# Start-up scheduling of the first projection block: extra PE warm-up matmuls, a longer hand-ordered span, early squares for block 2, and new pacing of the modulation rows and normalisation steps

A Trainium2 kernel in Tile, reviewed for correctness before it was run.

## The reference

~~~python
import jax, jax.numpy as jnp
from jax import lax
import numpy as np
D_MODEL = 1024
BATCH = 1
SEQ = 2048
DEPTH = 1
EPS = 1e-6
N_HEADS_ATT = 8
N_KV_HEADS = 2
HEAD_DIM_ATT = 64
GROUP_SIZE = N_HEADS_ATT // N_KV_HEADS
WINDOW = 128
BLOCK = 128
N_HEADS_M = 4
HEAD_DIM_M = 128
CHUNK = 128
CONV_WIDTH = 3
ATT_Q = N_HEADS_ATT * HEAD_DIM_ATT
ATT_KV = N_KV_HEADS * HEAD_DIM_ATT
M_W = N_HEADS_M * HEAD_DIM_M
MIX_WIDTH = ATT_Q + M_W
N_GATES = 4 * N_HEADS_M
IN_SIZES = [ATT_Q, ATT_KV, ATT_KV, M_W, M_W, M_W, M_W, N_GATES]
IN_COLS = int(sum(IN_SIZES))
IN_SPLITS = [int(s) for s in np.cumsum(IN_SIZES)[:-1]]
D_FF = ((8 * D_MODEL // 3 + 255) // 256) * 256
N_MOD = 6
kernel_name = "hymba_style_attn_mlstm_encoder_layer"
def rms_norm(x, g):
    xf = x.astype(jnp.float32)
    out = xf * lax.rsqrt(jnp.mean(xf * xf, axis=-1, keepdims=True) + EPS)
    return (out * g.astype(jnp.float32)).astype(x.dtype)
def centred_dwconv(u, w, b):
    k = w.shape[0]
    pad = k // 2
    s = u.shape[1]
    up = jnp.pad(u, ((0, 0), (pad, pad), (0, 0)))
    out = up[:, 0:s] * w[0]
    for j in range(1, k):
        out = out + up[:, j:j + s] * w[j]
    return out + b
def banded_attention(q, k, v, sink):
    b, s, _, hd = q.shape
    nb = s // BLOCK
    qb = q.astype(jnp.float32).reshape(b, nb, BLOCK, N_KV_HEADS, GROUP_SIZE, hd)
    def key_blocks(t):
        tp = jnp.pad(t.astype(jnp.float32), ((0, 0), (BLOCK, BLOCK), (0, 0), (0, 0)))
        tp = tp.reshape(b, nb + 2, BLOCK, N_KV_HEADS, hd)
        return jnp.concatenate([tp[:, :-2], tp[:, 1:-1], tp[:, 2:]], axis=2)
    kb = key_blocks(k)
    vb = key_blocks(v)
    scores = jnp.einsum('bnqkgd,bnskd->bnkgqs', qb, kb) * (hd ** -0.5)
    qpos = jnp.arange(nb)[:, None] * BLOCK + jnp.arange(BLOCK)[None, :]
    kpos = jnp.arange(nb)[:, None] * BLOCK - BLOCK + jnp.arange(3 * BLOCK)[None]
    dist = jnp.abs(kpos[:, None, :] - qpos[:, :, None])
    valid = (dist <= WINDOW) & (kpos >= 0)[:, None, :] & (kpos < s)[:, None, :]
    slopes = 2.0 ** (-8.0 * (jnp.arange(N_HEADS_ATT, dtype=jnp.float32) + 1.0) / N_HEADS_ATT)
    slopes = slopes.reshape(N_KV_HEADS, GROUP_SIZE)
    logits = scores - slopes[None, None, :, :, None, None] * dist[None, :, None, None].astype(jnp.float32)
    logits = jnp.where(valid[None, :, None, None], logits, -jnp.inf)
    sink_l = sink.astype(jnp.float32).reshape(N_KV_HEADS, GROUP_SIZE)[None, None, :, :, None]
    mx = jnp.maximum(jnp.max(logits, axis=-1), sink_l)
    p = jnp.exp(logits - mx[..., None])
    den = jnp.sum(p, axis=-1) + jnp.exp(sink_l - mx)
    p = p / den[..., None]
    out = jnp.einsum('bnkgqs,bnskd->bnqkgd', p, vb)
    return out.reshape(b, s, N_HEADS_ATT * hd)
def mlstm_chunkwise(q, k, v, i_pre, f_pre):
    b, s, h, d = q.shape
    nc = s // CHUNK
    def blocks(t):
        t = t.reshape((b, nc, CHUNK, h) + t.shape[3:])
        return jnp.moveaxis(t, 3, 2)
    qc = blocks(q) * (d ** -0.5)
    kc = blocks(k)
    vc = blocks(v)
    ig = blocks(i_pre)
    logf = blocks(jax.nn.log_sigmoid(f_pre))
    bcum = jnp.cumsum(logf, axis=-1)
    b_last = bcum[..., -1]
    a = b_last[..., None] - bcum + ig
    a_max = jnp.max(a, axis=-1)
    w = jnp.exp(a - a_max[..., None])
    kv_c = jnp.einsum('bchs,bchsk,bchsv->bchkv', w, kc, vc)
    n_c = jnp.einsum('bchs,bchsk->bchk', w, kc)
    def step(carry, inp):
        c_st, n_st, m_st = carry
        bl, am, kv, nn = inp
        m_new = jnp.maximum(bl + m_st, am)
        decay = jnp.exp(bl + m_st - m_new)
        inj = jnp.exp(am - m_new)
        c_new = decay[..., None, None] * c_st + inj[..., None, None] * kv
        n_new = decay[..., None] * n_st + inj[..., None] * nn
        return (c_new, n_new, m_new), (c_st, n_st, m_st)
    init = (jnp.zeros((b, h, d, d), jnp.float32),
            jnp.zeros((b, h, d), jnp.float32),
            jnp.zeros((b, h), jnp.float32))
    xs = (jnp.moveaxis(b_last, 1, 0), jnp.moveaxis(a_max, 1, 0),
          jnp.moveaxis(kv_c, 1, 0), jnp.moveaxis(n_c, 1, 0))
    _, (c_prev, n_prev, m_prev) = lax.scan(step, init, xs)
    c_prev = jnp.moveaxis(c_prev, 0, 1)
    n_prev = jnp.moveaxis(n_prev, 0, 1)
    m_prev = jnp.moveaxis(m_prev, 0, 1)
    tril = jnp.tril(jnp.ones((CHUNK, CHUNK), dtype=bool))
    dlog = bcum[..., :, None] - bcum[..., None, :] + ig[..., None, :]
    dlog = jnp.where(tril, dlog, -jnp.inf)
    g = bcum + m_prev[..., None]
    m_t = jnp.maximum(g, jnp.max(dlog, axis=-1))
    dw = jnp.exp(dlog - m_t[..., None])
    sc = jnp.einsum('bchtd,bchsd->bchts', qc, kc) * dw
    inter = jnp.exp(g - m_t)
    num = (jnp.einsum('bchts,bchsv->bchtv', sc, vc)
           + inter[..., None] * jnp.einsum('bchtk,bchkv->bchtv', qc, c_prev))
    den = jnp.sum(sc, axis=-1) + inter * jnp.einsum('bchtk,bchk->bcht', qc, n_prev)
    hout = num / jnp.maximum(jnp.abs(den), jnp.exp(-m_t))[..., None]
    return jnp.moveaxis(hout, 2, 3).reshape(b, s, h, d)
def hybrid_layer(x, c, w_mod, b_mod, g_norm1, w_in, conv_w, conv_b, b_gates, sink,
                 g_attn_out, g_mlstm_out, w_out, g_norm2, w_ffn_in, w_ffn_out):
    b, s, _ = x.shape
    mod = jax.nn.silu(c) @ w_mod + b_mod
    shift1, scale1, gate1, shift2, scale2, gate2 = [m[:, None, :] for m in jnp.split(mod, N_MOD, axis=-1)]
    hmix = rms_norm(x, g_norm1) * (1.0 + scale1) + shift1
    proj = hmix @ w_in
    q_a, k_a, v_a, q_m, k_m, v_m, o_m, gates = jnp.split(proj, IN_SPLITS, axis=-1)
    att = banded_attention(q_a.reshape(b, s, N_HEADS_ATT, HEAD_DIM_ATT),
                           k_a.reshape(b, s, N_KV_HEADS, HEAD_DIM_ATT),
                           v_a.reshape(b, s, N_KV_HEADS, HEAD_DIM_ATT), sink)
    att = rms_norm(att, g_attn_out).astype(x.dtype)
    qk = jax.nn.silu(centred_dwconv(jnp.concatenate([q_m, k_m], axis=-1), conv_w, conv_b))
    q_m, k_m = jnp.split(qk, 2, axis=-1)
    gates = gates.astype(jnp.float32) + b_gates.astype(jnp.float32)
    i_f, f_f, i_b, f_b = jnp.split(gates, 4, axis=-1)
    qm = q_m.astype(jnp.float32).reshape(b, s, N_HEADS_M, HEAD_DIM_M)
    km = k_m.astype(jnp.float32).reshape(b, s, N_HEADS_M, HEAD_DIM_M)
    vm = v_m.astype(jnp.float32).reshape(b, s, N_HEADS_M, HEAD_DIM_M)
    flip = lambda t: jnp.flip(t, axis=1)
    h_fwd = mlstm_chunkwise(qm, km, vm, i_f, f_f)
    h_bwd = flip(mlstm_chunkwise(flip(qm), flip(km), flip(vm), flip(i_b), flip(f_b)))
    h_m = rms_norm(h_fwd + h_bwd, g_mlstm_out.reshape(N_HEADS_M, HEAD_DIM_M))
    h_m = (jax.nn.sigmoid(o_m.astype(jnp.float32)) * h_m.reshape(b, s, M_W)).astype(x.dtype)
    mix = jnp.concatenate([att, h_m], axis=-1) @ w_out
    x = x + gate1 * mix
    hff = rms_norm(x, g_norm2) * (1.0 + scale2) + shift2
    gte, up = jnp.split(hff @ w_ffn_in, 2, axis=-1)
    ff = (jax.nn.silu(gte) * up) @ w_ffn_out
    return x + gate2 * ff
def setup_inputs(seed: int = 0) -> dict:
    key = jax.random.key(seed)
    ks = jax.random.split(key, 20)
    nrm = lambda k, shape, scale: jax.random.normal(k, shape, jnp.float32) * scale
    gain = lambda k, shape: 1.0 + 0.02 * jax.random.normal(k, shape, jnp.float32)
    fb = jnp.linspace(3.0, 6.0, N_HEADS_M, dtype=jnp.float32)
    b_gates = jnp.concatenate([
        nrm(ks[8], (DEPTH, N_HEADS_M), 0.1),
        fb + nrm(ks[9], (DEPTH, N_HEADS_M), 0.1),
        nrm(ks[10], (DEPTH, N_HEADS_M), 0.1),
        fb + nrm(ks[11], (DEPTH, N_HEADS_M), 0.1),
    ], axis=-1)
    return {
        "x": nrm(ks[0], (BATCH, SEQ, D_MODEL), 1.0),
        "c": nrm(ks[1], (BATCH, D_MODEL), 1.0),
        "w_mod": nrm(ks[2], (DEPTH, D_MODEL, N_MOD * D_MODEL), D_MODEL ** -0.5),
        "b_mod": nrm(ks[3], (DEPTH, N_MOD * D_MODEL), 0.02),
        "g_norm1": gain(ks[4], (DEPTH, D_MODEL)),
        "w_in": nrm(ks[5], (DEPTH, D_MODEL, IN_COLS), D_MODEL ** -0.5),
        "conv_w": nrm(ks[6], (DEPTH, CONV_WIDTH, 2 * M_W), CONV_WIDTH ** -0.5),
        "conv_b": nrm(ks[7], (DEPTH, 2 * M_W), 0.02),
        "b_gates": b_gates,
        "sink": nrm(ks[12], (DEPTH, N_HEADS_ATT), 0.5),
        "g_attn_out": gain(ks[13], (DEPTH, ATT_Q)),
        "g_mlstm_out": gain(ks[14], (DEPTH, M_W)),
        "w_out": nrm(ks[15], (DEPTH, MIX_WIDTH, D_MODEL), MIX_WIDTH ** -0.5),
        "g_norm2": gain(ks[16], (DEPTH, D_MODEL)),
        "w_ffn_in": nrm(ks[17], (DEPTH, D_MODEL, 2 * D_FF), D_MODEL ** -0.5),
        "w_ffn_out": nrm(ks[18], (DEPTH, D_FF, D_MODEL), D_FF ** -0.5),
        "g_final": gain(ks[19], (D_MODEL,)),
    }
def reference(x, c, w_mod, b_mod, g_norm1, w_in, conv_w, conv_b, b_gates, sink,
              g_attn_out, g_mlstm_out, w_out, g_norm2, w_ffn_in, w_ffn_out, g_final):
    for l in range(DEPTH):
        x = hybrid_layer(x, c, w_mod[l], b_mod[l], g_norm1[l], w_in[l], conv_w[l], conv_b[l],
                         b_gates[l], sink[l], g_attn_out[l], g_mlstm_out[l], w_out[l],
                         g_norm2[l], w_ffn_in[l], w_ffn_out[l])
    return rms_norm(x, g_final)
_drawn_inputs = setup_inputs
def setup_inputs(seed=0):
    import zlib
    import numpy as np
    out = dict(_drawn_inputs(seed))
    spreads = {}
    factors = {'g_norm1': 6.535,
     'conv_b': 200.0,
     'sink': 8.0,
     'g_attn_out': 63.798,
     'g_mlstm_out': 100.645,
     'g_norm2': 13.715,
     'g_final': 22.283}
    for name, (base, spread) in spreads.items():
        noise = np.random.default_rng([zlib.crc32(name.encode()), seed]).standard_normal(out[name].shape)
        drawn = base * np.exp(spread * noise) if base else spread * noise
        out[name] = __import__('jax').numpy.asarray(drawn.astype(out[name].dtype))
    for name, factor in factors.items():
        out[name] = (out[name] * factor).astype(out[name].dtype)
    return out
~~~

## The kernel before

This version passed the check below.

Parts that the change does not touch are left out, as marked.

~~~python
import math
from collections import deque
from contextlib import ExitStack
from itertools import chain, islice
import concourse.bass as bass
import concourse.tile as tile
from concourse import mybir
from concourse.masks import make_identity
from concourse._compat import with_exitstack
F32 = mybir.dt.float32
F32R = mybir.dt.float32r
BF16 = mybir.dt.bfloat16
I32 = mybir.dt.int32
AF = mybir.ActivationFunctionType
ALU = mybir.AluOpType
MUL, ADD, SUB, MAX, MIN = ALU.mult, ALU.add, ALU.subtract, ALU.max, ALU.min
PSUM = bass.MemoryType.PSUM
DRAM = bass.MemoryType.DRAM
P = 128
T = 2048
D = 1024
KT = D // P
NT = T // P
NB = T // 512
DFF = 2816
HA, KV, HD = 8, 2, 64
HM = 4
EPS = 1e-6
NEG = -1e30
C_QA, C_KA, C_VA, C_QM, C_KM, C_VM, C_OM, C_G = 0, 512, 640, 768, 1280, 1792, 2304, 2816
# ... lines 31 to 35 left out
):
# ... lines 37 to 41 left out
    cp = ctx.enter_context(tc.tile_pool(name="const", bufs=1))
    dp = ctx.enter_context(tc.tile_pool(name="dram", bufs=1, space=DRAM))
    pp = ctx.enter_context(tc.tile_pool(name="psum", bufs=2, space=PSUM))
    def bank(tag, name):
        return pp.tile([P, 512], F32, tag=tag, name=name, bufs={"g": 2, "a": 2, "b": 1, "c": 2, "d": 1}[tag])
# ... lines 47 to 50 left out
    vst_d = dp.tile([T, KV, 2, HD], F32, name="vst_d")
    vaug_d = dp.tile([T, HM, 129], F32, name="vaug_d")
    qk_d = dp.tile([2, HM, NB, P, 512], F32, name="qk_d")
    qst_d = dp.tile([HA, P, T], F32, name="qst_d")
    kst_d = dp.tile([KV, 2, P, T], F32, name="kst_d")
    mxa_d = dp.tile([NT, 512, P], F32, name="mxa_d")
    mxm_d = dp.tile([HM, NT, P, P], F32, name="mxm_d")
    og_d = dp.tile([NT, HM, P, P], F32, name="og_d")
    x1_d = dp.tile([T, D], F32, name="x1_d")
    bc_d = dp.tile([HM, NT, 4, P], F32, name="bc_d")
    gate_d = dp.tile([2, D], F32, name="gate_d")
    hop_d = dp.tile([2, 7, 4, P, 512], F32, name="hop_d")
    wo_d = dp.tile([7, 4, P, 512], F32, name="wo_d")
    a_d = dp.tile([7, DFF // P // 2, P, 2, 512], F32, name="a_d")
    ident = cp.tile([P, P], F32, name="ident")
    make_identity(nc, ident)
    ones_r = cp.tile([P, P], F32R, name="ones_r")
    dve.memset(ones_r.bitcast(F32), 1.0)
    ones = ones_r.bitcast(F32)
    cols = cp.tile([P, 112], F32, name="cols")
    sc_col = cp.tile([P, KT], F32, name="sc_col")
    mod = cp.tile([P, 6, KT], F32, name="mod")
    gs1 = cp.tile([P, KT], F32, name="gs1")
    gs2 = cp.tile([P, KT], F32, name="gs2")
    cvw = cp.tile([P, 3, KT], F32, name="cvw")
    cvb = cp.tile([P, KT], F32, name="cvb")
    gml = cp.tile([P, HM], F32, name="gml")
    O_G1, O_BM, O_G2, O_CB, O_CW, O_GA, O_GM, N_A, N_B = 0, 8, 56, 64, 72, 96, 100, 56, 48
    def rsqrt(pl, v, n, d, tag, bufs=2):
        vv, hh, yi, a = (pl.tile([P, n], dt, tag=tag + i, name=tag + i, bufs=bufs)
# ... lines 81 to 107 left out
    hp = ctx.enter_context(tc.tile_pool(name="big", bufs=1, side="left"))
    def big(i, name, shape=(P, 2, 512), dt=F32R):
        return hp.tile(list(shape), dt, tag=f"big{i}", name=name)
# ... lines 111 to 116 left out
    def squares(pl, xt):
        ssq = pl.tile([P, 4], F32, tag="ssq", name="ssq")
        for i in range(4):
            jk = pl.tile([P, D], BF16, tag="junk", name="junk", bufs=1)
            act.activation(jk, xt[i], AF.Square, accum_out=ssq[:, i:i + 1])
        return ssq
    def scaled(xt, r, on_act=False):
        for i in range(4):
# ... lines 125 to 133 left out
    def turn0(k):
        ps = bank("bd"[k % 2], "trn")
        for i in range(4):
            pe.transpose(ps[:, i * P:(i + 1) * P], xts[0][i][:, k * P:(k + 1) * P], ident)
        return ps
    def operand0(k, ps):
        t = s1.tile([P, 512], F32, tag="ntmp", name="ntmp", bufs=2)
# ... lines 141 to 143 left out
    def turned_split(pl, xt, k, gs, shift, dst):
        t = pl.tile([P, 512], F32, tag="ntmp", name="ntmp", bufs=2)
# ... lines 146 to 162 left out
    class ModSum:
        def __init__(self, m, z, tag):
            self.m, self.z, self.tag, self.ps = m, z, tag, None
            self.acc = s1.tile([P, 512], F32, tag="macc", name="macc")
# ... lines 167 to 192 left out
    def cols_steps(c0):
        pl, i = wslots[0]
        wslots.rotate(-1)
        r = pl.tile([P, D], F32, tag="wraw", name="wraw", bufs=1)
# ... lines 197 to 199 left out
        hi = pl.tile([P, D], F32R, tag=f"w{i}h", name="whi", bufs=1)
        lo = pl.tile([P, D], F32R, tag=f"w{i}l", name="wlo", bufs=1)
# ... lines 202 to 207 left out
    maskb = cp.tile([P, 2, P], F32, name="maskb")
    s1 = xs.enter_context(tc.tile_pool(name="sx", bufs=2, side="left", reuse_waits="tile"))
    with tc.tile_pool(name="sw", bufs=2, side="right", reuse_waits="tile") as sw:
        hand, pre = ExitStack(), ExitStack()
        others = {getattr(mybir.EngineType, e) for e in ("DVE", "Activation", "Pool", "SP")}
        hand.enter_context(tc.manual_schedule(engines={mybir.EngineType.PE}))
        pre.enter_context(tc.manual_schedule(engines=others))
        c8 = s1.tile([8, P], F32, name="c8", bufs=1)
        rows = [s1.tile([n, P], F32, name="rows", bufs=1) for n in (N_A, N_B)]
# ... lines 217 to 219 left out
        def load_x(n):
            r = []
            for i in range(4):
                t = (big(20 + 4 * n + i, "xt", (P, D), F32) if n in (1, 2) else
                     s1.tile([P, D], F32, tag="x4", name="xt", bufs=4))
                sp.dma_start(t, x[(4 * n + i) * P:(4 * n + i + 1) * P, :])
                r.append(t)
            return r
        xts = [load_x(0)]
        wm = {(m, 0): load_mod(m, 0) for m in (1, 0)}
        ps = bank("a", "colps")
        pe.transpose(ps[:, :KT], c8, ident[:KT, :KT])
        cc8 = s1.tile([P, KT], F32, name="cc8", bufs=1)
        th = s1.tile([P, KT], F32, name="th", bufs=1)
# ... lines 234 to 249 left out
        bg = sw.tile([P, 16], F32, name="bg", bufs=1)
        act.dma_start(bg, b_gates[0].partition_broadcast(P))
        NA, NV = 272, 384
        wh = sw.tile([P, KT, NA + NV], F32R, name="wnh", bufs=1)
        wl = sw.tile([P, KT, NA + NV], F32R, name="wnl", bufs=1)
        BD = (slice(0, 4), slice(4, 8))
# ... lines 256 to 275 left out
        def square1(ssq, xt, i):
            jk = s1.tile([P, D], BF16, tag="junk", name="junk", bufs=1)
            act.activation(jk, xt[i], AF.Square, accum_out=ssq[:, i:i + 1])
        def norm1(n, xt, ssq=None):
            hT.append(Kt(n, f"hT{n}"))
            scaled(xt, rsqrt(s1, squares(s1, xt) if ssq is None else ssq, 4, D, "rs"))
            yield True
            for k in range(KT):
                turned_split(s1, xt, k, gs1, mod[:, 0, :], hT[n])
                yield True
        wrow = deque(["big16", "big17", "big18", "big20"])
        def mod_row(m):
            for z in range(2):
                acc = sw.tile([P, 512], F32, tag="macc", name="macc", bufs=1)
                if m in (2, 5):
                    br = (s1 if m == 2 else wp).tile([1, 512], F32, tag="mrow" if m == 2 else "oth", name="brow", bufs=1)
                    sp.dma_start(br, b_mod[:, m * D + z * 512:m * D + (z + 1) * 512])
                for k in range(0, KT, 2):
                    w = (hp if "b" in wrow[0] else sw if "m" in wrow[0] else wp).tile([P, 2, 512], F32, tag=wrow[0], name="wmod", bufs=1)
# ... lines 295 to 302 left out
                if m in (2, 5):
                    hi = sw.tile([P, 512], F32R, tag="macch", name="macch", bufs=1)
                    lo = sw.tile([P, 512], F32R, tag="maccl", name="maccl", bufs=1)
# ... lines 306 to 314 left out
                    ps = bank("c", "modps")
                    column_sums(ps, acc, ones, True, True)
                    mod_bias(m, z, ps)
                yield True
        def nat_mm(n, i, pa, pv, ks):
            for o, cs in ((pa[:, :NA], slice(0, NA)), (pv[:, :NV], slice(NA, NA + NV))):
                for k in ks:
                    lh, ll = (hT[n](s, k, slice(i * P, (i + 1) * P)) for s in (0, 1))
                    mm3(o, lh, ll, wh[:, k, cs], wl[:, k, cs], k == 0, k == KT - 1)
                    yield True
        wn = [load_nat(0)]
        wm[1, 1] = load_mod(1, 1)
        wm[0, 1] = load_mod(0, 1)
        wn.append(load_nat(1))
        xts += [load_x(1), load_x(2)]
        for src, o, n in ((g_norm2, O_G2, 8), (conv_b, O_CB, 8), (conv_w[0], O_CW, 24), (g_attn_out, O_GA, 4), (g_mlstm_out, O_GM, 4)):
            sp.dma_start(rows[1][o - N_A:o - N_A + n, :], src.rearrange("o (a b) -> (o a) b", b=P))
        hT.append(Kt(0, "hT0"))
        ssq = squares(s1, xts[0])
        r = rsqrt(s1, ssq, 4, D, "rs")
        s10, s00 = ModSum(1, 0, "c"), ModSum(0, 0, "c")
        def warm(n, tag):
            ps = bank(tag, "warm")
            for _ in range(n):
                pe.matmul(ps[:, :P], ones, ones, start=True, stop=True)
        warm(18, "g")
        s10.pe(0, 1, 3, 5)
        s10.dve(2, 4, 6)
        s10.pe(7)
        scaled(xts[0], r, True)
        s10.total()
        s00.dve(0)
        s10.bias()
        s00.pe(1, 3)
        t0, t1 = turn0(0), turn0(1)
        s00.dve(2, 4, 5, 6)
        s00.pe(7)
        s00.total()
        warm(4, "g")
        nat_hi(0, -1)
        nat_hi(0, 0)
        s00.bias()
        scales(0)
        nat_lo(0, -1)
        nat_lo(0, 0)
        ops = {i: (bank("gga"[i], "pa"), bank("acc"[i], "pv")) for i in range(3)}
        def products0(k, turned=None):
            r = None
            parts = [(ops[i][m][:, :w], slice(i * P, (i + 1) * P), slice(o, o + w))
                     for i in range(3) for m, w, o in ((0, NA, 0), (1, NV, NA))]
            for n, (o, ts, cs) in enumerate(parts):
                pe.matmul(o, hT[0](0, k, ts), wh[:, k, cs], start=k == 0, stop=False)
                pe.matmul(o, hT[0](0, k, ts), wl[:, k, cs], start=False, stop=False)
                if n == 1 and turned:
                    r = turn0(turned)
            for o, ts, cs in parts:
                pe.matmul(o, hT[0](1, k, ts), wh[:, k, cs], start=False, stop=False)
            return r
        s11, s01 = ModSum(1, 1, "b"), ModSum(0, 1, "d")
        for k in range(4):
            operand0(k, t0)
            if k:
                nat_hi(0, k)
                nat_lo(0, k)
            t0, t1 = t1, products0(k, k + 2 if k < 2 else None)
            if k:
                s11.dve(*((0, 1, 2), (3,), (4, 5, 6))[k - 1])
            if k == 2:
                s11.pe(7)
        s11.total()
        s01.dve(*range(6))
        s11.bias()
        s01.pe(6, 7)
        t0 = turn0(4)
        ssq1 = s1.tile([P, 4], F32, tag="ssq", name="ssq")
        for i in range(-1, 2):
            nat_hi(1, i)
        for i in range(-1, 2):
            nat_lo(1, i)
        s01.total()
        for i in range(2):
            square1(ssq1, xts[1], i)
        s01.bias()
        scales(1)
        t1 = turn0(5)
        for k in range(4, KT):
            operand0(k, t0)
            if k > 5:
                nat_hi(1, k - 4)
                nat_lo(1, k - 4)
            if k < 6:
                t0, t1 = t1, products0(k, k + 2)
            else:
                t0 = t1
            if k in (5, 7):
                square1(ssq1, xts[1], (k - 1) // 2)
        pre.close()
        gn = cp.tile([P, 2, 2, HM, NT], F32, name="gn")
        bgv = bg.rearrange("p (d y h) -> p y d h", d=2, y=2)
        vecs = chain(mod_row(2), mod_row(3))
        VECS = {2.5: 1, 4: 2, 5.5: 2, 7: 2, 8.5: 1, 9: 1, 11: 2, 12.5: 2, 14: 2}
        EVERY = ((0, 0, 0, 0), (8, 8, 8, 8), (0, 2, 0, 0), (0, 0, 0, 0))
        for n in range(NB):
            if n + 1 < NB:
                nrm = norm1(n + 1, xts[n + 1], None if n else ssq1)
                next(nrm)
            if n == 0:
                xts.append(load_x(3))
            if n == 1:
                wrow = deque(["big24", "big25", "big26", "big27"])
                columns_of(1, N_A, N_B)
                dve.tensor_scalar(cvw, cols[:, O_CW:O_CW + 24].rearrange("p (j k) -> p j k", j=3), 0.5, None, MUL)
                dve.tensor_scalar(cvb, cols[:, O_CB:O_CB + KT], 0.5, None, MUL)
                dve.tensor_scalar(gml, cols[:, O_GM:O_GM + HM], 0.5, None, MUL)
            if n + 1 == NB:
                w_first = proj_cols(C_KM)
            for i in range(4):
                tt = 4 * n + i
                if tt < 3:
                    pa, pv = ops[i]
                else:
                    pa, pv = bank("g", "pa"), bank("a", "pv")
                ev = EVERY[n][i]
                for j, _ in enumerate(nat_mm(n, i, pa, pv, range(6 if tt < 3 else 0, KT))):
                    if ev and j % ev == ev - 1 or tt == 3 and j >= KT:
                        next(nrm, None)
                    if j == KT:
                        deque(islice(vecs, VECS.get(tt - 0.5, 0)), 0)
                if tt == 9:
                    deque(nrm, 0)
                    wrow = deque(["w1h", "w1l", "wm0", "wm1"])
                    xs.close()
                    wp = ctx.enter_context(tc.tile_pool(name="w", bufs=1, side="left", reuse_waits="tile"))
                    wslots.extend([(wp, 0), (wp, 1)])
                    vecs = chain(mod_row(4), mod_row(5))
                vs = sw.tile([P, KV, 2, HD], F32R, tag="vs", name="vs", bufs=1)
                va = sw.tile([P, HM, 129], F32, tag="va", name="va")
                pav = pa[:, :128].rearrange("p (k d) -> p k d", k=KV)
                act.activation(vs[:, :, 0, :], pav, AF.Copy)
                dve.tensor_tensor(vs[:, :, 1, :], pav, vs[:, :, 0, :].bitcast(F32), SUB)
                dve.tensor_tensor(gn[:, :, :, :, tt], pa[:, 128:144].rearrange("p (d y h) -> p y d h", d=2, y=2), bgv, ADD)
                act.activation(va[:, 0, :128], pa[:, 144:272], AF.Copy)
                act.activation(va[:, 1:, :128], pv[:, :384].rearrange("p (h d) -> p h d", d=128), AF.Copy)
                pool.memset(va[:, :, 128:129], 1.0)
                deque(islice(vecs, VECS.get(tt, 0)), 0)
                sp.dma_start(vst_d[tt * P:(tt + 1) * P], vs.bitcast(F32))
                sp.dma_start(vaug_d[tt * P:(tt + 1) * P], va)
        deque(vecs, 0)
        dve.scalar_tensor_tensor(gs2, mod[:, 4, :], 1.0, cols[:, O_G2:O_G2 + KT], ADD, MUL)
    s2 = s2s.enter_context(tc.tile_pool(name="s2", bufs=2, side="right", reuse_waits="tile"))
    rT, wT, eT, dec = (s2.tile([P, P], F32, name=n, bufs=1) for n in ("rT", "wT", "eT", "dec"))
    def proj_mm(ps, w, n):
        for k in range(KT):
            for i in range(3):
                pe.matmul(ps, w[i == 2][:, k, :], hT[n](i == 1, k), start=(k == 0 and i == 0),
                          stop=(k == KT - 1 and i == 2))
                yield True
    def conv_tile(j, h, ws_=None):
        w = ws_[0] if ws_ else proj_cols((C_QM, C_KM)[j] + h * P)
        kk = j * HM + h
        w0, w1, w2 = (cvw[:, i, kk:kk + 1] for i in range(3))
        edge = s2.tile([P, 2 * NB], F32, tag="edge", name="edge")
        prev = None
        def finish(a, n):
            t = s2.tile([P, 512], F32, tag="ctanh", name="ctanh")
# ... lines 480 to 484 left out
        for n in range(NB):
# ... lines 486 to 490 left out
            a = s2.tile([P, 512], F32, tag="cacc", name="cacc", bufs=4)
# ... lines 492 to 505 left out
    def qk_att(pl, tags, j):
        w = proj_cols(C_QA + j * P)
        wait = deque()
        for n in range(NB):
# ... lines 510 to 517 left out
            hi = pl.tile([P, 512], F32R, tag=tags[0][0], name="qhi", bufs=tags[0][1])
            lo = pl.tile([P, 512], F32R, tag=tags[1][0], name="qlo", bufs=tags[1][1])
# ... lines 520 to 534 left out
    def o_tiles(heads, blocks, ws_):
        if not ws_:
            ws_.extend(proj_cols(C_OM + h * P) for h in heads)
        for n in blocks:
            for h, w in zip(heads, ws_):
# ... lines 540 to 543 left out
                t = pl.tile([P, 512], F32, tag=tag, name="oth", bufs=1)
# ... lines 545 to 552 left out
    def load_v(h, n):
        va = s2.tile([P, 4, 129], F32, tag="mv", name="mv", bufs=2)
        sp.dma_start(va, vaug_d[n * 512:(n + 1) * 512, h, :].rearrange("(c p) d -> p c d", p=P))
        return va
    def load_qk(h, j, n):
        t = s2.tile([P, 512], F32, tag="mqk", name="mqk", bufs=4)
# ... lines 559 to 562 left out
    def mlstm(h, nb, nf, last):
        DS = float(128 ** -0.5)
        row = lambda d, cc: d * 64 + h * NT + cc
        cb = s2.tile([P, NT, 129], F32, tag="cb", name="cb", bufs=1)
        eTv = eT.rearrange("p (d r) -> p d r", d=2)
        def load_bc(cc):
            bc = s2.tile([P, 4, P], F32, tag="bc", name="bc", bufs=3)
# ... lines 570 to 572 left out
        def k_chunk(k_c, va_c, d, cc):
            kn = kns.get(cc)
            if kn is None:
                tp = bank("a", "ktp")
                pe.transpose(tp[:, :P], k_c, ident)
                kn = kns[cc] = s2.tile([P, P], F32, tag=f"kn{cc}", name="kn", bufs=1)
                act.activation(kn, tp[:, :P], AF.Copy)
            vw = s2.tile([P, 129], F32, tag="vw", name="vw", bufs=3)
# ... lines 581 to 614 left out
        def scores(cc):
# ... lines 616 to 623 left out
            ng = s2.tile([P, 2, P], F32, tag="ng", name="ng")
# ... lines 625 to 628 left out
            qs = s2.tile([P, 2, P], F32, tag="qs", name="qs")
# ... lines 630 to 632 left out
            sc = s2.tile([P, 2, P], F32, tag="sc", name="sc")
# ... lines 634 to 636 left out
        def products(cc, sc, qs, va_c, kv, cf):
            n, i = divmod(cc, 4)
            cn = None
            if kv:
                kvp = kv_mm(*kv)
                cn = s2.tile([P, 129], F32, tag="cf", name="cf")
# ... lines 643 to 655 left out
            if i == 0:
                out_[n] = (s2.tile([P, 4, P], F32, tag="hst", name="hst"), s2.tile([P, 4], F32, tag="mssq", name="mssq"))
            hst, ssq = out_[n]
            rd = s2.tile([P, 2], F32, tag="rd", name="rd")
            dve.scalar_tensor_tensor(rd, num[:, :, 128], -1.0, eTv[:, :, h * NT + cc], MUL, MAX)
# ... lines 661 to 664 left out
            jk = s2.tile([P, P], BF16, tag="mjk", name="mjk", bufs=1)
            act.activation(jk, hst[:, i, :], AF.Square, accum_out=ssq[:, i:i + 1])
            if i == 3:
                r = rsqrt(s2, ssq, 4, P, "mr")
                pool.tensor_tensor(hst, hst, r.unsqueeze(2).to_broadcast([P, 4, P]), MUL)
                later.append([5, lambda: store(n, hst)])
            return cn
        def store(n, hst):
# ... lines 673 to 675 left out
            og = s2.tile([P, 512], F32, tag="og", name="og", bufs=1)
# ... lines 677 to 687 left out
    def att_loads(bi, kv):
# ... lines 689 to 691 left out
        q = s3.tile([P, 4, P], F32R, tag="aq", name="aq")
        sp.dma_start(q.bitcast(F32), qst_d[kv * 4:kv * 4 + 4, :, bi * P:(bi + 1) * P].rearrange("h p t -> p h t"))
        kk = s3.tile([P, 2, 3 * P], F32R, tag="ak", name="ak")
        sp.dma_start(kk[:, :, :nk * P].bitcast(F32), kst_d[kv, :, :, ks].rearrange("z p t -> p z t"))
        v = s3.tile([P, 3, P], F32R, tag="av", name="av", bufs=4)
        sp.dma_start(v[:, :nk, :].bitcast(F32), vst_d[ks, kv].rearrange("(n p) z d -> p n (z d)", p=P))
        return bi, kv, nk, (k0 - bi + 1) * P, q, kk, v
    class Unit:
        def __init__(self, bi, kv, nk, j0, q, kk, v):
            self.bi, self.kv, self.nk, self.j0, self.q, self.kk, self.v = bi, kv, nk, j0, q, kk, v
            self.NK = nk * P
            self.nmx = s3.tile([P, 4], F32, tag="nmx", name="nmx")
            self.rs = s3.tile([P, 4], F32, tag="ars", name="ars")
            self.p, self.pt = [], []
        def score(self, g):
# ... lines 707 to 710 left out
            p = s3.tile([P, 3 * P], F32, tag="ap", name="ap", bufs=8)
# ... lines 712 to 716 left out
        def normalize(self):
            dn = s3.tile([P, 4], F32, tag="adn", name="adn")
# ... lines 719 to 724 left out
        def transpose(self, i):
# ... lines 726 to 730 left out
            hi = s3.tile([P, 512], F32R, tag="apth", name="apth", bufs=3)
            lo = s3.tile([P, 512], F32R, tag="aptl", name="aptl", bufs=3)
            split(tp, hi, lo)
            self.pt.append((hi, lo))
        def values(self, i):
# ... lines 736 to 742 left out
            if i == self.nk - 1:
                t = s3.tile([64, 512], F32, tag="at", name="at")
# ... lines 745 to 748 left out
    gbig = s2.tile([P, NT, 129], F32, tag="cb", name="gates", bufs=1)
# ... lines 750 to 753 left out
    def gates():
# ... lines 755 to 772 left out
        rw = s2.tile([1, 3, P], F32, name="rw", bufs=1)
# ... lines 774 to 790 left out
        sr = s2.tile([1, 2, P], F32, name="sr", bufs=1)
        act.activation(sr.rearrange("o j r -> o (j r)"), ps[:1, :2 * P], AF.Copy)
        mn = s2.tile([1, P], F32, name="mn", bufs=1)
# ... lines 794 to 833 left out
    def w_out_load(c_, k):
        r = [s2.tile([P, 2, 256], F32, tag="mqk", name=t, bufs=4) for t in ("bx", "by")]
# ... lines 836 to 838 left out
    def w_out_gate(c_):
        gb = (wp.tile([P, 2, 256], F32, tag="oth", name="gb", bufs=1) if c_ else
              s2.tile([P, 2, 256], F32, tag="og", name="gb", bufs=1))
# ... lines 842 to 844 left out
    def w_out_ops():
# ... lines 846 to 850 left out
        for n, (c_, k) in enumerate(at_):
# ... lines 852 to 864 left out
            ta = s2.tile([P, 2, 256], F32, tag="bc", name="ts", bufs=3)
            tb = s2.tile([P, 2, 256], F32, tag="hst", name="ts")
# ... lines 867 to 899 left out
    assert min(due) > 1 << 20
    win.close()
    tags2 = (("cacc", 4), ("ctanh", 2))
    first = [qk_att(s2, tags2, j) for j in (4, 0, 1, 2)]
# ... lines 904 to 916 left out
    assert not fill and not later
    s2s.close()
    s3s, mxs = ExitStack(), ExitStack()
    s3 = s3s.enter_context(tc.tile_pool(name="s3", bufs=2, side="right", reuse_waits="tile"))
    bias = s3.tile([P, HA, 3 * P], BF16, name="abias", bufs=1)
    skb = s3.tile([P, HA], F32, name="skb", bufs=1)
    nsk = s3.tile([P, HA], F32, name="nsk", bufs=1)
    sp.dma_start(skb, sink[0].partition_broadcast(P))
    dve.tensor_scalar(nsk, skb, -1.0, None, MUL)
    dd = s3.tile([P, 3 * P], F32, tag="ap", name="dd", bufs=8)
    d2 = s3.tile([P, 3 * P], F32, tag="ap", name="d2", bufs=8)
# ... lines 928 to 936 left out
    BO = tuple(range(NB))
    TO = [4 * n + i for n in BO for i in range(4)]
# ... lines 939 to 952 left out
    class Pair:
        def __init__(self, p):
            self.tt = TO[2 * p]
            self.pl = mx if p else w0
            self.ops = []
        def load_a(self):
            self.a = self.pl.tile([P, 2, 4, P], F32, tag="ma", name="ma")
            sp.dma_start(self.a.rearrange("p i k t -> p (i k) t"),
                         mxa_d.rearrange("n (k p) t -> (n k) p t", p=P)[4 * self.tt:4 * self.tt + 8].rearrange("a p t -> p a t"))
        def load_m(self):
            self.m = self.pl.tile([P, 2, 4, P], F32, tag="mm", name="mm")
            for i in range(2):
                sp.dma_start(self.m[:, i], mxm_d[:, self.tt + i].rearrange("h p t -> p h t"))
        def load_gate(self):
            self.og = wp.tile([P, 2, 4, P], F32, tag="wraw", name="og", bufs=1)
            sp.dma_start(self.og.rearrange("p i k t -> p (i k) t"), og_d[self.tt:self.tt + 2].rearrange("i h p t -> p (i h) t"))
        def square(self, i, sq):
            act.activation(sq, self.a[:, i], AF.Square)
# ... lines 971 to 986 left out
        def sums(self, s2_):
            self.s2 = s2_
            pool.tensor_tensor(self.a21, self.a11, self.a21, SUB)
            pool.tensor_tensor(s2_, self.a22, self.a21, SUB)
        def s1(self):
            pool.tensor_tensor(self.a11, self.s2, self.a11, ADD)
        def s4(self):
# ... lines 994 to 1008 left out
    w0 = w0s.enter_context(tc.tile_pool(name="w0", bufs=1, side="left", reuse_waits="tile"))
    def first_pair(cur):
        cur.load_a()
        cur.load_m()
        cur.t = t = w0.tile([P, 4, P], F32, name="ms0")
# ... lines 1014 to 1062 left out
    finish_wo(0)
    s3s.close()
    mx = mxs.enter_context(tc.tile_pool(name="mx", bufs=2, side="right", reuse_waits="tile"))
    mring = deque([(mx, "m0"), (mx, "m1")] + [(wp, f"w{i}{z}") for i in (1, 0) for z in "hl"]
                  + [(hp, f"big{i}") for i in range(28, 32)])
    oslots.append((mx, "ms2"))
    def mring_tile(name):
        pl, tag = mring[0]
        mring.rotate(-1)
        return pl.tile([P, 2, 512], F32R, tag=tag, name=name, bufs=1)
    def load_xr(tt):
        xr = mx.tile([P, D], F32, tag="xr", name="xr", bufs=5)
        sp.dma_start(xr, x[tt * P:(tt + 1) * P, :])
        return xr
    def ms2():
        return mx.tile([P, 512], F32, tag="ms2", name="ms2", bufs=1)
    def diag():
        return mx.tile([P, 2, P], F32, tag="dg", name="dg")
    def out_proj(pr, xr, after):
        M0, M1 = slice(0, 512), slice(512, 1024)
        b1, b2, b5 = bank("g", "ops"), bank("c", "ops"), bank("a", "ops")
        for u, (ps, first, i, m) in enumerate(((b1, True, 0, M0), (b2, True, 0, M0), (b1, False, 0, M1), (b5, True, 1, M1),
                                               (b1, False, 1, M1), (b5, False, 0, M1), (b1, False, 1, M0))):
            w, (hi, lo) = pr.ops[u], wo[u]
            for k in range(4):
# ... lines 1088 to 1090 left out
                if k == 3:
                    dve.tensor_tensor(xr[i][:, m], xr[i][:, m], ps, ADD)
                    if u > 4:
                        i = u - 5
                        sp.dma_start(x1_d[(pr.tt + i) * P:(pr.tt + i + 1) * P, :], xr[i])
                    after(u)
                yield True
    rest = ExitStack()
    rest.enter_context(tc.manual_schedule(engines={getattr(mybir.EngineType, e) for e in ("DVE", "Activation", "Pool", "SP")}))
    w1 = w0s.enter_context(tc.tile_pool(name="w1", bufs=2, side="left", reuse_waits="tile"))
# ... lines 1101 to 1103 left out
    nx2.load_gate()
    xr = [load_xr(nxt.tt)]
    ps = bank("a", "aps")
    for i in range(2):
# ... lines 1108 to 1110 left out
    sq = w1.tile([P, 2, 4, P], F32, tag="msq", name="msq", bufs=1)
# ... lines 1112 to 1120 left out
    nxt.both()
    nxt.s1()
    nxt.s4()
    pull(28)
# ... lines 1125 to 1130 left out
    for u in (4, 5):
        start_wo(u)
    xr.append(load_xr(nxt.tt + 1))
    nx3.load_a()
    finish_wo(3)
# ... lines 1136 to 1145 left out
    OPS = ("B11", "B21", "T2", "T1", "T3", "B22", "T4")
    class Rows:
        def __init__(self, p, xr):
            self.xr, self.z, self.cs = xr, p // 2, slice(p % 2 * 256, p % 2 * 256 + 256)
            self.ssq = xd.tile([P, 2], F32, tag="ssq", name="ssq")
            self.t, self.n = [], 0
        def square(self, i):
            jk = xd.tile([P, D], BF16, tag="junk", name="junk", bufs=1)
            act.activation(jk, self.xr[i], AF.Square, accum_out=self.ssq[:, i:i + 1])
        def scale(self, r):
            for i in range(2):
                act.activation(self.xr[i], self.xr[i], AF.Copy, scale=r[:, i:i + 1])
        def new(self):
            return xd.tile([P, 512], F32, tag="n2", name="n2", bufs=9)
# ... lines 1160 to 1173 left out
        def step(self, i):
# ... lines 1175 to 1192 left out
            if i in (20, 25):
                g = 2 * (i > 20)
                b11, b12, b22 = self.t[g], self.b12, self.b22
                t3 = wp.tile([P, 512], F32, tag="oth", name="n3", bufs=1) if g else self.new()
# ... lines 1197 to 1210 left out
    def norm2(hh, z, tags, lead):
        n = BO[2 * hh + z]
        xt = [pools["ff"].tile([P, D], F32, tag="xt", name="x1t", bufs=4) for _ in range(4)]
# ... lines 1214 to 1216 left out
        new = lambda: xp.tile([P, 512], F32, tag="n2", name="n2", bufs=5)
        for _ in range(lead):
            yield True
        ssq = xp.tile([P, 4], F32, tag="ssq", name="ssq")
        for i in range(4):
            jk = xp.tile([P, D], BF16, tag="junk", name="junk", bufs=1)
            act.activation(jk, xt[i], AF.Square, accum_out=ssq[:, i:i + 1])
            yield True
        r = rsqrt(xp, ssq, 4, D, "rs")
        yield True
        yield True
# ... lines 1228 to 1268 left out
    def ring_tile(name, shape=(P, 2, 512)):
        pl, tag = ring[0]
        ring.rotate(-1)
        return pools[pl].tile(list(shape), F32R, tag=tag, name=name, bufs=1)
    def load_raw(j, early=False):
        v = lambda t: t.rearrange("p (k c) -> p k c", c=P)
        g = wp.tile([P, D], F32, tag="wraw", name="graw", bufs=1)
        a21 = wp.tile([P, 512], F32, tag="oth", name="A21", bufs=1)
        a22 = (xd.tile([P, 512], F32, tag="n2", name="A22r", bufs=9) if early else
               pools["ff"].tile([P, 512], F32, tag="tm", name="A22r", bufs=2))
# ... lines 1279 to 1283 left out
    def weights(raw, early=False, last_first=False):
# ... lines 1285 to 1291 left out
        f1, f2 = (xd.tile([P, 512], F32, tag="n2", name="sf", bufs=9) if early else
                  pools["ff"].tile([P, 512], F32, tag="sf", name="sf", bufs=2) for _ in range(2))
# ... lines 1294 to 1316 left out
    HI, LO = (5, 12, 17, 19, 21, 23, 25), (5, 13, 18, 20, 22, 24, 26)
    FIRST = (1, 2, 5, 8, 16, 20, 24)
    rows = None
    for p in range(NPR):
# ... lines 1321 to 1333 left out
        for i in range(28):
            if i == 0 and p:
                xr0.append(load_xr(cur.tt + 1))
            if i == 0 and nx2:
                nx2.load_m()
            if i == 12 and nx2:
                nx2.load_gate()
            if i == 9 and nxt:
                xr = [load_xr(nxt.tt)]
            if i == 19:
                nx3 = Pair(p + 3) if p + 3 < NPR else None
# ... lines 1345 to 1349 left out
            if p == 0:
# ... lines 1351 to 1358 left out
                if i == 14:
                    w0s.close()
                    xd = xds.enter_context(tc.tile_pool(name="xd", bufs=2, side="left", reuse_waits="tile"))
            if nx2:
                if i == 2:
                    sq = [(xd.tile([P, 512], F32, tag="n2", name="msq", bufs=9) if p else
                           w1.tile([P, 512], F32, tag="sq", name="msq")).rearrange("p (k t) -> p k t", k=4) for _ in range(2)]
# ... lines 1366 to 1381 left out
            if nx2 and i == 9 + dl:
                parts = [(ps[:, :2], 2, 512)] + ([(prev.ssq, 2, D)] if prev else [])
                r = rsqrt(mx, parts, 2 * len(parts), None, f"ar{len(parts)}")
                nx2.diagonal(r, diag())
            if nxt:
# ... lines 1387 to 1390 left out
                if i == 15:
                    nxt.s1()
                if i == 16:
                    nxt.s4()
# ... lines 1395 to 1403 left out
        while fill:
            pull()
    xds.close()
    mxs.close()
    xp = ctx.enter_context(tc.tile_pool(name="xp", bufs=2, side="left", reuse_waits="tile"))
    with tc.tile_pool(name="ff", bufs=1, side="right", reuse_waits="tile") as ff:
        NJ = DFF // P
        def ot(name, shape=(P, 512), dt=F32):
            return ff.tile(list(shape), dt, tag="ot", name=name, bufs=6)
        AOP = {o: i for i, o in enumerate(("A11", "A12", "S4", "A22", "S1", "S2", "S3"))}
# ... lines 1414 to 1419 left out
        def pair(hh, j, ws_, hop, after=lambda u: None, then=lambda u: None):
# ... lines 1421 to 1430 left out
            stores()
            s1_, g0, t0, u2, c5, u3 = (ot(n) for n in ("s1", "g0", "t0", "u2", "c5", "u3"))
            ps1, ps2, ps5 = bank("g", "fp"), bank("c", "fp"), bank("a", "fp")
            prod(0, ps1, True)
# ... lines 1435 to 1458 left out
            if not kept:
                a0, a1 = (ff.tile([P, 512], F32, tag=f"ka{i}", name=f"ka{i}", bufs=1) for i in range(2))
# ... lines 1461 to 1485 left out
        JO = [m * KH + j for j in range(KH) for m in range(2)]
        units = [(0, j) for j in JO] + [(1, j) for j in reversed(JO)]
        wseq = deque(JO[2:] + JO[-2::-1])
        A, B, BOTH = slice(0, 1), slice(1, 2), slice(0, 2)
        REFILL = {3: [(0, BOTH)], 4: [(1, BOTH)], 5: [(2, BOTH)], 6: [(3, A)], 7: [(3, B), (4, A)],
                  8: [(4, B), (5, A)], 9: [(5, B), (6, A)], 10: [(6, B)]}
        raw, = raws
        for n, (hh, j) in enumerate(units[:-1]):
# ... lines 1494 to 1500 left out
            STEPS = (0, 0, 0, 2, 2, 1, 2) if n == 0 else (0, 0, 1, 1, 2, 2, 1)
            def beside(u):
# ... lines 1503 to 1505 left out
                if turn or n == NJ:
                    for o, part in REFILL.get(u + 7 * (n == NJ), ()):
                        finish_op(o, part)
                if turn:
# ... lines 1510 to 1521 left out
        def from_ring(rg, name, shape):
            pl, tag = rg[0]
            rg.rotate(-1)
            return pools[pl].tile(list(shape), F32R, tag=tag, name=name, bufs=4 if tag == "xt" else 1)
# ... lines 1526 to 1542 left out
        def load_w2(b, k):
            if b < 2:
                if k < 2:
                    t = xp.tile([P, 512], F32, tag="n2", name="w2n", bufs=5)
# ... lines 1547 to 1550 left out
            elif k == NJ // 2 - 1:
                t = wp.tile([P, 512], F32, tag="oth", name="w2o", bufs=1)
# ... lines 1553 to 1562 left out
        def op_w(u, k):
            x0, x1_, y = (W2[b].get(k) for b in range(3))
            if u == "A11":
                return split_w(x0)
# ... lines 1567 to 1593 left out
        g2h = wp.tile([P, D], F32, tag="wraw", name="g2h", bufs=1)
# ... lines 1595 to 1609 left out
        stores()
        rest.close()
        deps = xp.tile([P, 1], F32, name="deps", bufs=1)
        dve.memset(deps, D * EPS)
        gfb = [ff.tile([P, 512], F32, tag="sf", name="gfb", bufs=2) for _ in range(2)]
        for m in range(2):
            sp.dma_start(gfb[m], g_final[m * 512:(m + 1) * 512].partition_broadcast(P))
        M = (slice(0, 512), slice(512, 1024))
        ra, rb = [], []
        def x1_row(tt, slot):
            t = big(slot, "x1r", (P, D), F32)
            sp.dma_start(t, x1_d[tt * P:(tt + 1) * P, :])
            return t
        def root(v0, v1):
            vv, hh, yi, a = (xp.tile([P, 1], dt, tag="fr" + i, name="fr" + i, bufs=2)
# ... lines 1625 to 1633 left out
        def square(z, m, o):
            jk = xp.tile([P, D], BF16, tag="junk", name="junk", bufs=1)
            act.activation(jk[:, M[m]], z[:, M[m]], AF.Square, accum_out=o)
        def row1(i):
            tt = TO[8 * (i // 4) + 4 + i % 4]
            xr = x1_row(tt, i % 2)
            z = rb[i]
            dve.tensor_tensor(z, z, xr, ADD)
            ssq = xp.tile([P, 2], F32, tag="fssq", name="fssq")
            jk = xp.tile([P, D], BF16, tag="junk", name="junk", bufs=1)
            act.activation(jk, z, AF.Square, accum_out=ssq[:, 0:1])
            r = root(deps, ssq[:, 0:1])
            for m in range(2):
                dve.scalar_tensor_tensor(z[:, M[m]], z[:, M[m]], r[:, 0:1], gfb[m], MUL, MUL)
            sp.dma_start(out[tt * P:(tt + 1) * P, :], z)
        sq0 = [xp.tile([P, 2], F32, tag="fssq0", name="fssq0", bufs=8) for _ in range(8)]
        def row0(i):
# ... lines 1651 to 1656 left out
        def evac(u, i, ps):
            if u == "A11":
                ra.append(big(16 + i, "ra", (P, D), F32))
            if u == "S3":
                rb.append(big(24 + i, "rb", (P, D), F32) if i < 4 else
                          ff.tile([P, D], F32, tag="xt", name="rb", bufs=4))
# ... lines 1663 to 1672 left out
            else:
                row0_half(i, 0, ps)
                tt = TO[8 * (i // 4) + i % 4]
                r = root(sq0[i][:, 0:1], sq0[i][:, 1:2])
                act.activation(a[:, M[1]], a[:, M[1]], AF.Copy, scale=r[:, 0:1])
                dve.scalar_tensor_tensor(a[:, M[0]], a[:, M[0]], r[:, 0:1], gfb[0], MUL, MUL)
                sp.dma_start(out[tt * P:(tt + 1) * P, :], a)
        eight = "gacbdcag"
        FIRST = ("A11", "S1", "A12")
        for u in ("A11", "S2", "S3", "A22", "S1", "S4", "A12"):
            KL = 7 if u == "A12" else 2
# ... lines 1684 to 1703 left out
            for i in range(8):
                for k, (a, w) in enumerate(tail):
                    mms(i, KH - KL + k, a, w)
                evac(u, i, ps[i])
        hand.close()
_INS = ['x', 'c', 'w_mod', 'b_mod', 'g_norm1', 'w_in', 'conv_w', 'conv_b', 'b_gates', 'sink',
        'g_attn_out', 'g_mlstm_out', 'w_out', 'g_norm2', 'w_ffn_in', 'w_ffn_out', 'g_final']
_OUTS = [((1, 2048, 1024), 'float32')]
def kernel(**inputs):
# ... lines 1713 to 1719 left out
    for name in _INS:
        a = _np.ascontiguousarray(inputs[name])
        arrays[f"in_{name}_dram"] = a
        args.append(nc.dram_tensor(f"in_{name}_dram", a.shape, _mybir.dt.from_np(a.dtype), kind="ExternalInput").ap())
    for i, (shape, dtype) in enumerate(_OUTS):
        dt = _mybir.dt.from_np(_np.dtype(dtype))
        args.append(nc.dram_tensor(f"out_{i}_dram", shape, dt, kind="ExternalOutput").ap())
# ... lines 1727 to 1732 left out
~~~

## The change

The change aims to keep the tensor engine busy and the other engines in a known order through the first 512-token block. Five more warm-up matmuls fill a gap after the first transposes, and the hand-ordered span of DVE, Activation, Pool and SP now runs to the end of block 0. The row sums of squares that block 2's norm needs are computed one tile at a time beside the matmuls of token tiles 1 and 2, so `norm1(2)` can start with its statistics ready. `VECS` and `EVERY` are retimed to match.

~~~diff
--- before.py
+++ after.py
@@ -346,8 +346,9 @@
         s00.dve(0)
         s10.bias()
         s00.pe(1, 3)
         t0, t1 = turn0(0), turn0(1)
+        warm(5, "g")
         s00.dve(2, 4, 5, 6)
         s00.pe(7)
         s00.total()
         warm(4, "g")
@@ -407,17 +408,19 @@
             else:
                 t0 = t1
             if k in (5, 7):
                 square1(ssq1, xts[1], (k - 1) // 2)
-        pre.close()
         gn = cp.tile([P, 2, 2, HM, NT], F32, name="gn")
         bgv = bg.rearrange("p (d y h) -> p y d h", d=2, y=2)
         vecs = chain(mod_row(2), mod_row(3))
-        VECS = {2.5: 1, 4: 2, 5.5: 2, 7: 2, 8.5: 1, 9: 1, 11: 2, 12.5: 2, 14: 2}
-        EVERY = ((0, 0, 0, 0), (8, 8, 8, 8), (0, 2, 0, 0), (0, 0, 0, 0))
+        ssqs = {1: ssq1, 2: s1.tile([P, 4], F32, tag="ssq", name="ssq")}
+        VECS = {3: 1, 4.5: 2, 6: 2, 7: 2, 8.5: 1, 9: 1, 11: 2, 12.5: 2, 14: 2}
+        EVERY = ((0, 0, 0, 0), (0, 5, 5, 5), (0, 2, 0, 0), (0, 0, 0, 0))
         for n in range(NB):
+            if n == 1:
+                pre.close()
             if n + 1 < NB:
-                nrm = norm1(n + 1, xts[n + 1], None if n else ssq1)
+                nrm = norm1(n + 1, xts[n + 1], ssqs.get(n + 1))
                 next(nrm)
             if n == 0:
                 xts.append(load_x(3))
             if n == 1:
@@ -435,8 +438,10 @@
                 else:
                     pa, pv = bank("g", "pa"), bank("a", "pv")
                 ev = EVERY[n][i]
                 for j, _ in enumerate(nat_mm(n, i, pa, pv, range(6 if tt < 3 else 0, KT))):
+                    if tt in (1, 2) and j in (3, 11):
+                        square1(ssqs[2], xts[2], 2 * tt - 2 + j // 8)
                     if ev and j % ev == ev - 1 or tt == 3 and j >= KT:
                         next(nrm, None)
                     if j == KT:
                         deque(islice(vecs, VECS.get(tt - 0.5, 0)), 0)
~~~

## The check

The check is the build for the chip, then a run in the instruction-level simulator with its race detector on. The run must end, and the outputs must be finite and agree with the reference within bounds. The ways it can end:

A. it passes
B. a data race: two accesses to the same memory (SBUF, PSUM or DRAM) that nothing orders, a PSUM bank conflict among them
C. a semaphore race: a wait that different increments can meet, or an increment or clear that is not ordered with a wait and can change what the wait sees
D. deadlock or hang: instructions wait on each other for ever, whether the build finds the cycle, the simulator stops, or the run times out
E. NaN or inf turns up in an output or on the way
F. wrong values: finite, but they differ from the reference by more than the check allows
G. a read of memory that was never written or still holds another tile's data, or an access out of bounds
H. the build refuses the kernel: no space, an operand or instruction that the hardware rules do not allow, or a check of the builder such as low-precision accumulation
I. the chip stops the program with an error

## The review, before the run

**Early squares for block 2 (least trust).** `ssqs[2]` is a `[P, 4]` tile. It needs four `square1` calls, one for each `xts[2][i]`, and each call writes only `ssq[:, i:i + 1]`. The only writer is:

`if tt in (1, 2) and j in (3, 11): square1(ssqs[2], xts[2], 2 * tt - 2 + j // 8)`

Here `j` counts the yields of `nat_mm(n, i, pa, pv, range(6 if tt < 3 else 0, KT))`. For `tt` 1 and 2 the range is `range(6, 8)`, because `products0` already did k = 0..5 for the first three tiles. `nat_mm` yields once per k for each of two column groups, so there are 2 × 2 = 4 yields and `j` runs 0..3.

- `tt=1, j=3` writes column 0.
- `tt=2, j=3` writes column 2.
- `j=11` never occurs, so columns 1 and 3 are never written. A 16-yield tile would be needed, and those start at `tt = 3`.

The reader is `norm1(n + 1, xts[n + 1], ssqs.get(n + 1))` at n = 1. The tile is not None, so `squares` is skipped. `rsqrt(s1, ssq, 4, D, "rs")` then takes all four columns.

Tag `ssq` in `s1` has two slots, and this is the third tile of the tag after `ssq` and `ssq1`. Its slot therefore holds an older tile's sums. Columns 1 and 3 still belong to that tile, and the simulator refuses such a read. If the read were allowed, half of block 2's rows would be scaled by other rows' norms, giving finite but wrong values.

**Slots of `ssq`.** The first tile is consumed by the first `rsqrt`. `ssq1` is consumed by `next(nrm)` at n = 0, before the first `square1` on `ssqs[2]`. The later `squares` for block 3 also finds a free slot. There is no slot cycle.

**Longer `pre` span.** Block 0 now runs in program order on DVE, Activation, Pool and SP, with PE already ordered by `hand`.
- `load_x(3)` reuses the `x4` slots, whose last readers are the `turn0` transposes, all earlier.
- `tt = 3` takes the "g" and "a" banks of `ops[0]`, which are evacuated earlier in program order.
- `vs` (one buffer), `va` and `junk` are reused only after earlier reads.
- No slot request was found that precedes the last access of the tile it replaces, so no deadlock appears.

**`warm(5, "g")`.** It writes a "g" bank that nothing reads, as the existing warm calls do. The transposes before it sit in "b" and "d". The two "g" slots rotate among finished warm tiles before `ops` takes them. Safe.

**`EVERY`.** Block 1 becomes `(0, 5, 5, 5)`. With 16 yields, steps fall at j = 4, 9 and 14, so three tiles give nine calls for eight `turned_split` steps. `hT[2]` is complete before n = 2. Block 0 still gets eight steps at `tt == 3, j >= KT`.

**`VECS`.** Both versions total eight steps before the chain is replaced at `tt == 9`: 1+2+2+2+1. The half keys 4.5 and 8.5 fall on tiles with 16 yields, so `j == KT` is reached. The first step still runs before `wrow` switches to `big24`..`big27`. `xts[1]`, which held those slots, is last read at `tt = 3`.

**PSUM.** The matmuls of `mod_row(2)` move to other points but stay in bank "c", whose `pv1` and `pv2` are evacuated by tile 2. There is no overlap with the open groups in "g" and "a".

**Shapes and dtypes.** `square1` is unchanged, and its index stays within 0..3.

A 4%, B 1%, C 1%, D 4%, E 4%, F 6%, G 78%, H 1%, I 1%

Forecast: G.

## The result

The version read memory that it had not written, or went out of bounds.

~~~text
RuntimeError: Attempt to read data for sbuf tensor ssq_589 (id: 95) accessed memory that's potentially conflicting with
  - ssq_219 (line 118, id: 68)
~~~

## The repair

A later version passed the same check. Against the failing version:

~~~diff
--- before.py
+++ after.py
@@ -433,20 +433,20 @@
                 w_first = proj_cols(C_KM)
             for i in range(4):
                 tt = 4 * n + i
                 if tt < 3:
                     pa, pv = ops[i]
                 else:
                     pa, pv = bank("g", "pa"), bank("a", "pv")
                 ev = EVERY[n][i]
                 for j, _ in enumerate(nat_mm(n, i, pa, pv, range(6 if tt < 3 else 0, KT))):
-                    if tt in (1, 2) and j in (3, 11):
-                        square1(ssqs[2], xts[2], 2 * tt - 2 + j // 8)
+                    if tt in (1, 2) and j in (1, 3):
+                        square1(ssqs[2], xts[2], 2 * tt - 2 + j // 2)
                     if ev and j % ev == ev - 1 or tt == 3 and j >= KT:
                         next(nrm, None)
                     if j == KT:
                         deque(islice(vecs, VECS.get(tt - 0.5, 0)), 0)
                 if tt == 9:
                     deque(nrm, 0)
                     wrow = deque(["w1h", "w1l", "wm0", "wm1"])
                     xs.close()
                     wp = ctx.enter_context(tc.tile_pool(name="w", bufs=1, side="left", reuse_waits="tile"))
~~~

## Why

**The lines at fault.** The new tile has four columns, and these lines alone are meant to fill them:

`if tt in (1, 2) and j in (3, 11):`
`square1(ssqs[2], xts[2], 2 * tt - 2 + j // 8)`

`j` counts the yields of `nat_mm(n, i, pa, pv, range(6 if tt < 3 else 0, KT))`. `nat_mm` yields once for each `k` in each of two column groups. For `tt` below 3 the range is 6 and 7, because `products0` has already covered k = 0 to 5 for those tiles. That makes 2 × 2 = 4 yields, so `j` runs from 0 to 3 and never reaches 11.

The calls that happen are:
- `tt=1, j=3`: index 2 − 2 + 0 = 0.
- `tt=2, j=3`: index 4 − 2 + 0 = 2.

Columns 1 and 3 are never written. The pair (3, 11) and the divisor 8 fit a tile with 16 yields, and those begin at `tt = 3`.

**How the message arises.** The pool `s1` has `bufs=2` and no `ssq` tile in it overrides that. The first `ssq` tile is made by `squares(s1, xts[0])`, the second is `ssq1`, and the third is `ssqs[2]`. The third takes its slot at its first write, at `tt=1`; the tensor named in the message shows that this was the first tile's slot.

At n = 1, `norm1(n + 1, xts[n + 1], ssqs.get(n + 1))` receives that tile, skips `squares` and hands it to `rsqrt(s1, ..., 4, D, "rs")`. A read of four columns meets two that still belong to the first tile. The message names `ssq_219` at line 118 as the conflicting tensor, and line 118 is the `pl.tile([P, 4], F32, tag="ssq", name="ssq")` in `squares`. The other call of `squares` in this span, for block 3, comes later and fills all its columns. So the tile being read, `ssq_589`, is taken to be `ssqs[2]`; the message gives no line for it.

**What the repair does.** `j in (1, 3)` lies inside the four yields, and `j // 2` is 0 for j = 1 and 1 for j = 3. The indices become 0 and 1 at `tt=1`, and 2 and 3 at `tt=2`. Every column now has the sum for its own tile of `xts[2]`. This is a cure: the missing values are computed, where a `memset` of the tile would have given the read written bytes but left two wrong sums.

**What is unrelated.** The repair changes only those two lines. `warm(5, "g")`, the moved `pre.close()`, and the new `VECS` and `EVERY` all remain in the version that passed, so none of them caused this failure.

**What stays open.** The message names neither the columns nor the reading instruction, and the body of `rsqrt` is left out. No run shows whether the retiming made the kernel faster.

## On a chip

Yes, by the code; no chip run or skill page is shown for it: columns 1 and 3 would most likely still hold block 0's sums, so token tiles 9 and 11 would be scaled by other rows' norms. The result would be finite, with an error of a few percent expected in those rows' scale, because a sum of 1024 squared unit normals varies by about 4%. Whether that exceeds the output bounds was not run.

## The review in hindsight

The forecast of G was right, for the cause the run shows. The deciding step was to count the yields of `nat_mm` for the short range instead of assuming a full tile: "so there are 2 × 2 = 4 yields and `j` runs 0..3", followed by "`j=11` never occurs, so columns 1 and 3 are never written."

The second useful step was to count tiles of the tag against its slots. "Its slot therefore holds an older tile's sums" foretold a clash with an older `ssq` tile, and the tool named a tensor made at line 118, in `squares`. The count also said which kind of G to expect: bytes of an older tile, not bytes that were never written.

The places the review closed as safe, namely the longer `pre` span, the extra warm-up, `EVERY`, `VECS` and the PSUM banks, are all kept in the version that passed. No real flaw in it shows.

## What to carry to other kernels

When work is hooked onto chosen trips of another loop, count that loop's trips for each case in which the hook is active; a shortened first case can make a trip number unreachable without any error at the hook. List the indices the hook really writes and compare them with what the reader takes. In a rotating pool, a column that is skipped in a reused slot holds an earlier tile's data, so the fault surfaces at the reader, which may be far from the loop that missed it.
